# A change to a kernel

A Trainium2 kernel in raw Bass. Each change is traced through the code before it is run; then its result is given, and at the end why.

## The inputs

From the reference program:

~~~python
D_MODEL = 2048
BATCH = 1
SEQ = 256
DEPTH = 1
CHUNK = 64
D_HGRN = D_MODEL // 2
HGRN_HEAD_DIM = 128
HGRN_HEADS = D_HGRN // HGRN_HEAD_DIM
D_POOL = D_MODEL - D_HGRN
POOL_WINDOWS = (2, 4, 8, 16)
N_POOL_GROUPS = len(POOL_WINDOWS)
POOL_GROUP_DIM = D_POOL // N_POOL_GROUPS
D_IN = 4 * D_HGRN + D_POOL
D_FF = 5632
RMS_EPS = 1e-6
kernel_name = "hymba_style_hgrn2_pool_macaron_block"
_drawn_inputs = setup_inputs
def setup_inputs(seed: int = 0) -> dict:
    key = jax.random.key(seed)
    ks = jax.random.split(key, 20)
    n = jax.random.normal
    def gain(k, d):
        return 1.0 + 0.02 * n(k, (DEPTH, d), jnp.float32)
    return {
        "x": n(ks[0], (BATCH, SEQ, D_MODEL), jnp.float32),
        "ffn1_pre_g": gain(ks[1], D_MODEL),
        "ffn1_w_gate": n(ks[2], (DEPTH, D_MODEL, D_FF), jnp.float32) * D_MODEL ** -0.5,
        "ffn1_w_up": n(ks[3], (DEPTH, D_MODEL, D_FF), jnp.float32) * D_MODEL ** -0.5,
        "ffn1_w_down": n(ks[4], (DEPTH, D_FF, D_MODEL), jnp.float32) * D_FF ** -0.5,
        "ffn1_post_g": gain(ks[5], D_MODEL),
        "mix_pre_g": gain(ks[6], D_MODEL),
        "w_in": n(ks[7], (DEPTH, D_MODEL, D_IN), jnp.float32) * D_MODEL ** -0.5,
        "hgrn_lb_logits": n(ks[8], (DEPTH + 1, D_HGRN), jnp.float32),
        "hgrn_g_norm": gain(ks[9], HGRN_HEAD_DIM),
        "w_pool": n(ks[10], (DEPTH, N_POOL_GROUPS, POOL_GROUP_DIM, POOL_GROUP_DIM), jnp.float32) * POOL_GROUP_DIM ** -0.5,
        "pool_scale": gain(ks[11], D_POOL),
        "w_out": n(ks[12], (DEPTH, D_MODEL, D_MODEL), jnp.float32) * D_MODEL ** -0.5,
        "mix_post_g": gain(ks[13], D_MODEL),
        "ffn2_pre_g": gain(ks[14], D_MODEL),
        "ffn2_w_gate": n(ks[15], (DEPTH, D_MODEL, D_FF), jnp.float32) * D_MODEL ** -0.5,
        "ffn2_w_up": n(ks[16], (DEPTH, D_MODEL, D_FF), jnp.float32) * D_MODEL ** -0.5,
        "ffn2_w_down": n(ks[17], (DEPTH, D_FF, D_MODEL), jnp.float32) * D_FF ** -0.5,
        "ffn2_post_g": gain(ks[18], D_MODEL),
    }
def setup_inputs(seed=0):
    import zlib
    import numpy as np
    out = dict(_drawn_inputs(seed))
    spreads = {}
    factors = {'ffn1_pre_g': 3.28,
     'ffn1_post_g': 4.731,
     'hgrn_g_norm': 24.148,
     'pool_scale': 18.369,
     'mix_post_g': 10.977,
     'ffn2_pre_g': 18.521,
     'ffn2_post_g': 35.168}
    for name, (base, spread) in spreads.items():
        noise = np.random.default_rng([zlib.crc32(name.encode()), seed]).standard_normal(out[name].shape)
        drawn = base * np.exp(spread * noise) if base else spread * noise
        out[name] = __import__('jax').numpy.asarray(drawn.astype(out[name].dtype))
    for name, factor in factors.items():
        out[name] = (out[name] * factor).astype(out[name].dtype)
    return out
~~~

## The kernel

This version passes the check below. Parts that the changes do not touch are left out, as marked.

~~~python
import concourse.bass as bass
from concourse import mybir
from concourse.alu_op_type import AluOpType as ALU
from contextlib import ExitStack
P = 128
SEQ, D, FF = 256, 2048, 5632
TOK = SEQ // P
KC = D // P
FC = FF // P
NT = 512
FTILES = FF // NT
DN = D // NT
DH = D // 2
HEADS = DH // P
INTILES = 5 * DH // NT
WINDOWS = (2, 4, 8, 16)
WMAX = max(WINDOWS)
EPS = 1e-6
LEVELS = (1, 2, 4, 8, 16, 32, 64)
RING = 8
AHEAD = 5
SPLIT = 4
UNITS = {1: ((0, 0), (0, 1), (1, 0), (1, 1), (0, 2), (1, 2), (0, 3), (1, 3)),
         2: ((0, 0), (1, 0), (0, 1), (1, 1), (0, 2), (1, 2), (0, 3), (1, 3))}
XCOLS = ((0, 256), (256, 512), (512, 1024), (1024, 1536), (1536, 2048))
NS = 6
PLAIN = KC // 2 - NS
UP = 16 + 2 * PLAIN * (FTILES - 1)
NQ = NS * (FTILES - 1)
U1 = 0
D1 = U1 + UP
IN = D1 + 2 * FC
OUT = IN + 8 * INTILES
U2 = OUT + 2 * KC
D2 = U2 + UP
END = D2 + 2 * FC
RING_ORDER = (6, 5, 2, 3, 7, 0, 1, 4)
def slot(g):
    for b, d in ((U1, D1), (U2, D2)):
        if b + 16 <= g < d:
            return (g - b) % 2
        if b + RING <= g < b + 16:
            return (2, 3, 0, 1, 4, 2, 0, 1)[g - b - RING]
        if b <= g < b + RING:
            return RING_ORDER[g - b]
    return RING_ORDER[(g - (D2 if g >= D2 else D1)) % RING]
LOADS, FREED = [], []
for _g in range(END):
    _same = [i for i in range(_g) if slot(i) == slot(_g)]
    LOADS.append(len(_same) + 1)
    FREED.append(_same[-1] + 1 if _same else 0)
def area(q):
    return (q + 1) % 3
T2, T4, T3, T1, B22, B11, B21 = range(7)
G_FFN1, G_MIX, G_FFN2, LB0, LB1, PSC = 0, 16, 32, 48, 56, 64
VROWS = 72
VEARLY = G_MIX
TB = (4, 5, 6)
JUNK = 7
def build(nc, x_d, g1pre_d, w1g_d, w1u_d, w1d_d, g1post_d, mixpre_d, win_d, lb_d, gnorm_d,
          wpool_d, psc_d, wout_d, mixpost_d, g2pre_d, w2g_d, w2u_d, w2d_d, g2post_d, out_d):
# ... lines 62 to 64 left out
    ACT = mybir.ActivationFunctionType
    AX = mybir.AxisListType
    K = 1024
    base = (nc.sbuf_base + 63) // 64 * 64
    def at(name, kib, shape, dt=f32):
        return nc.alloc_sbuf_tensor_at(name, shape, dt, offset=base + int(kib * K))
    raw = at("raw", 0, [P, RING, 1024])
    wlo = at("wlo", 0, [P, RING, 1024], f32r)
    whi = at("whi", 32, [P, RING, 1024], f32r)
# ... lines 74 to 83 left out
    U = [at(f"U{n}", kib, [P, NT]) for n, kib in enumerate((144, 146, 30, 62))]
# ... lines 85 to 91 left out
    h_d = [nc.dram_tensor(f"gated{f}", (FTILES, P, TOK * NT), f32, kind="Internal").ap() for f in range(2)]
# ... lines 93 to 111 left out
    T = at("T", 64, [P, HEADS, SEQ])
# ... lines 113 to 121 left out
    S = at("S", 124, [P, HEADS, 3 * P])
# ... lines 123 to 125 left out
    with ExitStack() as ctx:
        ps = [ctx.enter_context(nc.psum_tensor(f"ps{i}", [P, NT], f32)) for i in range(8)]
        def sem(name):
            return ctx.enter_context(nc.semaphore(name))
        raw_in = [sem(f"raw_in{i}") for i in range(RING)]
        s_in = [sem("s_in_0"), sem("s_in_1")]
        s_t, s_bhi, s_blo, s_thi, s_tlo = (sem(n) for n in ("s_t", "s_bhi", "s_blo", "s_thi", "s_tlo"))
        sf_ok, sfhi_ok, sprep_ok = sem("sf_ok"), sem("sfhi_ok"), sem("sprep_ok")
        p_done, p1_ok, post_ok = sem("p_done"), sem("p1_ok"), sem("post_ok")
        h_st = [sem("h_st_0"), sem("h_st_1")]
        h_in = [sem("h_in_first"), sem("h_in_odd"), sem("h_in_even")]
        hi_ready, lo_ready = sem("hi_ready"), sem("lo_ready")
        w_used = sem("w_used")
        x_in = [sem(f"x_in{i}") for i in range(len(XCOLS))]
        vec_in, vrest_in, gain_in, mixw_in = sem("vec_in"), sem("vrest_in"), sem("gain_in"), sem("mixw_in")
        ident_ok, consts_ok = sem("ident_ok"), sem("consts_ok")
        vcol_tr, vcol_ok = sem("vcol_tr"), sem("vcol_ok")
        silu_ok, h_ok = sem("silu_ok"), sem("h_ok")
        h_tr, h_hi, h_lo = sem("h_tr"), sem("h_hi"), sem("h_lo")
        y_done, y_free, y_sq = sem("y_done"), sem("y_free"), sem("y_sq")
        ms_ok, r_ok = sem("ms_ok"), sem("r_ok")
        xn_ok, x_sq = sem("xn_ok"), sem("x_sq")
        x_tr, x_hi, x_lo = sem("x_tr"), sem("x_hi"), sem("x_lo")
        u_tr, u_hi, u_lo = sem("u_tr"), sem("u_hi"), sem("u_lo")
        dv, gp = sem("dv"), sem("gp")
        nat_ok, in_tr, in_ev, fk_ok = sem("nat_ok"), sem("in_tr"), sem("in_ev"), sem("fk_ok")
        lb_in, lb_exp = sem("lb_in"), sem("lb_exp")
        lev_ready, lev_done, s_last = sem("lev_ready"), sem("lev_done"), sem("s_last")
        o_done, o_sq, hms_ok, hr_ok, orn_ok = (sem(n) for n in ("o_done", "o_sq", "hms_ok", "hr_ok", "orn_ok"))
        pool_mm, pool_ev, wp_mm, yp_hi, yp_lo = (sem(n) for n in ("pool_mm", "pool_ev", "wp_mm", "yp_hi", "yp_lo"))
        yrec_ok, yr_tr, yr_hi, yr_lo = (sem(n) for n in ("yrec_ok", "yr_tr", "yr_hi", "yr_lo"))
# ... lines 157 to 162 left out
        def flat(ap):
            return ap.rearrange("p a b -> p (a b)")
        def block_sum(ap, part):
            return ap[:, part].rearrange("p a b c -> p (a b c)")
        def stored(f, u):
            return 16 * ((6, 5)[u % 2] * f + u // 2 + 1)
        def back(u):
            return 0 if u == 0 else 2 - u % 2
        def landed(f, u):
            return 16 * (f + 1 if u == 0 else 5 * f + (u + 1) // 2)
        @block.sync
        def _(sp):
            def load(g, src):
                if FREED[g]:
                    sp.wait_ge(w_used, FREED[g])
                dst = raw[:, slot(g), :]
                if src.shape[1] == 2:
                    dst = dst.rearrange("p (c f) -> p c f", c=2)
                sp.dma_start(dst, src).then_inc(raw_in[slot(g)], 16)
            def up(b, w):
                f = 0 if b == U1 else 1
                rows = [m[0].rearrange("(c p) f -> p c f", p=P) for m in w]
                def part(m, pair, j):
                    return rows[m][:, 2 * pair:2 * pair + 2, j * NT:(j + 1) * NT]
                def plain(j, i):
                    for m in range(2):
                        load(b + 16 + 2 * PLAIN * (j - 1) + 2 * i + m, part(m, NS + i, j))
                def sums(j, s):
                    q = NS * (j - 1) + s
                    dst = stg[q % 2]
                    if q >= 2:
                        sp.wait_ge(s_t, NQ * f + q - 1)
                        sp.wait_ge(s_blo, NQ * f + q - 1)
                    else:
                        sp.wait_ge(w_used, b + 5)
                    sp.dma_start(dst[:, 0:2, :], part(1, s, j)).then_inc(s_in[q % 2], 16)
                    sp.dma_start(dst[:, 2:4, :], part(0, s, j)).then_inc(s_in[q % 2], 16)
# ... lines 200 to 220 left out
            def store_h(f, u):
                sp.wait_ge(h_ok, 2 * (FTILES * f + u + 1))
                sp.dma_start(h_d[f][u], flat(gated_h[u % 2][:])).then_inc(h_st[u % 2], 16)
            def load_h(f, u):
                sp.wait_ge(h_st[u % 2], stored(f, u))
                if u >= 3:
                    sp.wait_ge(h_tr, 2 * (FTILES * f + u - 1))
                sp.dma_start(flat(h_back[back(u)][:]), h_d[f][u]).then_inc(h_in[back(u)], 16)
# ... lines 229 to 252 left out
            def load_x(n):
                cols = slice(*XCOLS[n])
                sp.dma_start(x[:, :, cols], xv[:, :, cols]).then_inc(x_in[n], 16)
# ... lines 256 to 273 left out
        def _(pool):
            count = [0]
            def link(ins):
                count[0] += 1
                ins.then_inc(gp, 1)
                pool.wait_ge(gp, count[0])
            link(nc.gpsimd.memset(ident[:], 0.0))
            nc.gpsimd.affine_select(out=ident[:], in_=ident[:], compare_op=ALU.not_equal, fill=1.0, base=0,
                                    pattern=[[-1, P]], channel_multiplier=1).then_inc(ident_ok, 1)
            link(nc.gpsimd.memset(mhalf[:], -0.5))
            def inv_root(n, k, t0=0, t1=TOK):
                pool.wait_ge(ms_ok, n)
                nc.gpsimd.tensor_tensor(rr[:, k, t0:t1], ms[:, k, t0:t1], mhalf[:, t0:t1], ALU.pow).then_inc(r_ok, 1)
            def load_gain(b, gain):
                pool.wait_ge(w_used, b)
                pool.dma_start(gpost[:], gain[0:1, :].broadcast_to([P, D])).then_inc(gain_in, 16)
            def token_sums(f, part):
                if f:
                    pool.wait_ge(u_lo, (23, 28)[part])
                else:
                    pool.wait_ge(x_lo, 3 * part + 3)
                k0 = 6 * part
                if part:
                    pool.wait_ge(gp, count[0])
                link(nc.gpsimd.tensor_tensor(xf[:].rearrange("p n c t -> p (n c) t"), xT_hi[:, k0:k0 + 6, :].bitcast(f32),
                                             xT_lo[:, k0:k0 + 6, :].bitcast(f32), ALU.add))
                a11, a12, a21, a22 = (xf[:, :, c, t * P:(t + 1) * P] for t in range(TOK) for c in range(2))
                link(nc.gpsimd.tensor_tensor(Sf[:, part, 0], a21, a22, ALU.add))
                link(nc.gpsimd.tensor_tensor(Sf[:, part, 1], Sf[:, part, 0], a11, ALU.subtract))
                nc.gpsimd.tensor_tensor(Sf[:, part, 2], a21, a11, ALU.subtract)
                link(nc.gpsimd.tensor_tensor(Sf[:, part, 3], a12, Sf[:, part, 1], ALU.subtract))
                nc.gpsimd.sem_inc(sf_ok, 1)
            def weight_sums(f, q):
                w, r = sraw[area(q)], stg[q % 2]
                pool.wait_ge(s_in[q % 2], 32 * (NQ // 2 * f + q // 2 + 1))
                if q >= 3:
                    pool.wait_ge(p_done, 7 * (NQ * f + q - 2))
                elif q == 1:
                    pool.wait_ge(w_used, (U2 if f else U1) + 14)
                link(nc.gpsimd.tensor_tensor(w[:, T3:T1 + 1, :], r[:, 0:1, :].broadcast_to([P, 2, NT]),
                                             r[:, 1:3, :], ALU.subtract))
                link(nc.gpsimd.tensor_tensor(w[:, T2, :], r[:, 1, :], w[:, T1, :], ALU.subtract))
                nc.gpsimd.tensor_tensor(w[:, T4, :], r[:, 3, :], w[:, T2, :], ALU.subtract).then_inc(s_t, 1)
            token_sums(0, 0)
            token_sums(0, 1)
            weight_sums(0, 0)
            inv_root(1, 0)
            for q in range(1, NQ):
                weight_sums(0, q)
            load_gain(D1, g1post_d)
            inv_root(2, 1, 0, 1)
            inv_root(3, 1, 1, 2)
            pool.wait_ge(w_used, IN)
            pool.dma_start(gn_sb[:], gnorm_d[0:1, :].broadcast_to([P, P])).then_inc(mixw_in, 16)
            pool.dma_start(wp_sb[:], wpool_d[0].rearrange("g (c p) d -> p (g c) d", p=P)).then_inc(mixw_in, 16)
            inv_root(4, 2)
            for wi, w in enumerate(WINDOWS):
                link(nc.gpsimd.memset(band[:, wi, :], 1.0 / w))
                for t in range(w - 1):
                    link(nc.gpsimd.memset(band[:, wi, t:t + 1], 1.0 / (t + 1)))
                for c0, n in ((0, SEQ), (SEQ, P)):
                    b = band[:, wi, c0:c0 + n]
                    link(nc.gpsimd.affine_select(out=b, in_=b, compare_op=ALU.is_ge, fill=0.0, base=0,
                                                 pattern=[[1, n]], channel_multiplier=-1))
                    link(nc.gpsimd.affine_select(out=b, in_=b, compare_op=ALU.is_ge, fill=0.0, base=w - 1,
                                                 pattern=[[-1, n]], channel_multiplier=1))
                    link(nc.gpsimd.tensor_tensor(b[:, 0:P], b[:, 0:P], ident[:], ALU.subtract))
            for li, m in enumerate(LEVELS):
                link(nc.gpsimd.memset(mask[:, li, :], 1.0))
                n = P // (2 * m)
                for blk in range(2):
                    v = mask[:, li, 64 * blk:64 * blk + 64].rearrange("p (j m) -> p j m", m=m)
                    link(nc.gpsimd.affine_select(out=v, in_=v, compare_op=ALU.is_ge, fill=0.0, base=0,
                                                 pattern=[[-2 * m, n], [0, m]], channel_multiplier=1))
                    ins = nc.gpsimd.affine_select(out=v, in_=v, compare_op=ALU.is_ge, fill=0.0, base=m - 1,
                                                  pattern=[[2 * m, n], [0, m]], channel_multiplier=-1)
                    if li < len(LEVELS) - 1 or blk == 0:
                        link(ins)
            ins.then_inc(consts_ok, 1)
            pool.wait_ge(hms_ok, 1)
            nc.gpsimd.tensor_tensor(flat(hrr[:]), flat(hms[:]), mhalf[:], ALU.pow).then_inc(hr_ok, 1)
            load_gain(OUT, mixpost_d)
            inv_root(5, 3, 0, 1)
            inv_root(6, 3, 1, 2)
            token_sums(1, 0)
            token_sums(1, 1)
            weight_sums(1, 0)
            inv_root(7, 4)
            for q in range(1, NQ):
                weight_sums(1, q)
            load_gain(D2, g2post_d)
            inv_root(8, 5, 0, 1)
            inv_root(9, 5, 1, 2)
        @block.scalar
        def _(act):
            def hi(g):
                if g >= END:
                    return
                act.wait_ge(raw_in[slot(g)], 16 * LOADS[g])
                nc.scalar.activation(whi[:, slot(g), :], raw[:, slot(g), :], ACT.Copy).then_inc(hi_ready, 1)
            def plain_hi(b, j, i):
                for m in range(2):
                    hi(b + 16 + 2 * PLAIN * (j - 1) + 2 * i + m)
            def block_hi(f, j, s):
                q = NS * (j - 1) + s
                act.wait_ge(s_in[q % 2], 32 * (NQ // 2 * f + q // 2 + 1))
                if q >= 3:
                    act.wait_ge(p_done, 7 * (NQ * f + q - 2))
                elif q == 1:
                    act.wait_ge(w_used, (U2 if f else U1) + 14)
                nc.scalar.activation(flat(shi[area(q)][:, B22:B21 + 1, :]), flat(stg[q % 2][:, 1:4, :]),
                                     ACT.Copy).then_inc(s_bhi, 1)
            def sum_hi(f, j, s):
                q = NS * (j - 1) + s
                act.wait_ge(s_t, NQ * f + q + 1)
                nc.scalar.activation(flat(shi[area(q)][:, T2:T1 + 1, :]), flat(sraw[area(q)][:, T2:T1 + 1, :]),
                                     ACT.Copy).then_inc(s_thi, 1)
            def token_sums_hi(f, part):
                act.wait_ge(sf_ok, 2 * f + part + 1)
                nc.scalar.activation(block_sum(S_hi, part), block_sum(Sf, part), ACT.Copy).then_inc(sfhi_ok, 1)
            squares = {x_sq: 0, y_sq: 0}
            before = []
            def square(dst, src, signal):
                if before:
                    act.wait_ge(*before[-1])
                squares[signal] += 1
                before.append((signal, squares[signal]))
                nc.scalar.activation(ps[JUNK][:], src, ACT.Square, accum_out=dst).then_inc(signal, 1)
            def x_hi_part(step, g0, s):
                act.wait_ge(x_tr, 8 * step + s + 1)
                for c in range(2):
                    k = 2 * s + c
                    ins = nc.scalar.activation(xT_hi[:, k, :], ps[TB[s % 3]][:, c * SEQ:(c + 1) * SEQ],
                                               ACT.Copy, scale=vcol[:, g0 + k:g0 + k + 1])
                ins.then_inc(x_hi, 1)
            def x_square(n):
                for t in range(TOK):
                    square(ss[:, 0, t, n:n + 1], x[:, t, n * NT:(n + 1) * NT], x_sq)
            def unit_square(k, step, u):
                t, n = UNITS[step][u]
                act.wait_ge(xn_ok, 8 * (step - 1) + u + 1)
                square(ss[:, k, t, n:n + 1], x[:, t, n * NT:(n + 1) * NT], x_sq)
            def unit_hi(step, g0, u):
                t, n = UNITS[step][u]
                act.wait_ge(u_tr, 8 * (step - 1) + u + 1)
                act.wait_ge(xn_ok, 8 * (step - 1) + {0: 3 - step, 4: 6, 6: 8}.get(u, u + 1))
                for c in range(4):
                    k = 4 * n + c
                    ins = nc.scalar.activation(xT_hi[:, k, t * P:(t + 1) * P], ps[TB[u % 3]][:, c * P:(c + 1) * P],
                                               ACT.Copy, scale=vcol[:, g0 + k:g0 + k + 1])
                ins.then_inc(u_hi, 1)
            def hidden_hi(f, u):
                if u == 0:
                    act.wait_ge(p_done, 7 * NQ * (f + 1))
                    act.wait_ge(post_ok, 8 * (FTILES - 1) * (f + 1))
                for c in range(2):
                    act.wait_ge(h_tr, 2 * (FTILES * f + u) + 1 + c)
                    nc.scalar.activation(flat(hT_hi[:, 4 * u + 2 * c:4 * u + 2 * c + 2, :]), ps[4 + c][:],
                                         ACT.Copy).then_inc(h_hi, 1)
            def silu(b, j):
                f, k = (0, 0) if b == U1 else (1, 4)
                act.wait_ge(w_used, b + 16 + 2 * PLAIN * j - 1)
                if j == 0:
                    act.wait_ge(r_ok, 7 if f else 1)
                if j >= 2:
                    act.wait_ge(h_st[j % 2], stored(f, j - 2))
                for t in range(TOK):
                    nc.scalar.activation(gated_h[j % 2][:, t, :], ps[t][:], ACT.Silu,
                                         scale=rr[:, k, t:t + 1]).then_inc(silu_ok, 1)
# ... lines 443 to 469 left out
            def up_tile(b, j):
# ... lines 471 to 486 left out
                else:
                    block_hi(f, j + 1, 0)
                act.wait_ge(p_done, 7 * (NQ * f + NS * j - 1) + 1)
                act.wait_ge(post_ok, 8 * pp)
                nc.scalar.activation(U[0][:], ps[4][:], ACT.Copy).then_inc(p1_ok, 1)
                if last:
# ... lines 493 to 504 left out
            def up(b):
                first_tile(b)
                for j in range(1, FTILES):
                    up_tile(b, j)
            def y_square(k, i, t, n):
                square(ss[:, k, t, 2 * i + n:2 * i + n + 1], ps[2 * n + t][:], y_sq)
            def pair_middle(k, d, b):
                act.wait_ge(y_done, 4 * d + 1)
                y_square(k, 0, 0, 0)
                y_square(k, 0, 1, 0)
                act.wait_ge(w_used, b)
                y_square(k, 0, 0, 1)
                y_square(k, 0, 1, 1)
                hi(b + AHEAD - 1)
            def pair_last(k, d, b, between):
                hi(b + 1)
                for t in range(TOK):
                    for n in range(2):
                        if t and n:
                            act.wait_ge(w_used, b)
                        else:
                            act.wait_ge(y_done, 4 * d + 2 + 2 * t + n)
                        y_square(k, 1, t, n)
                        between(t, n)
            def to_mixer(k, b, g0):
                def between(t, n):
                    if (t, n) == (0, 1):
                        hi(b + 2)
                    if (t, n) == (1, 0):
                        unit_hi(1, g0, 0)
                        hi(b + 3)
# ... lines 536 to 557 left out
                def between(t, n):
                    if (t, n) == (0, 1):
                        hi(b + 2)
                    if (t, n) == (1, 0):
                        unit_hi(2, g0, 0)
                        hi(b + 3)
# ... lines 564 to 580 left out
            def down(b, d, k):
                for i in range(2):
                    for h in range(FC - 1 if i == 0 else FC - SPLIT):
                        hi(b + FC * i + h + AHEAD)
                        if i == 0 and h % 4 == 2 and h // 4 + 1 < FTILES:
                            hidden_hi(0 if b == D1 else 1, h // 4 + 1)
                    if i == 0:
                        pair_middle(k, d, b + FC)
# ... lines 589 to 598 left out
            for p in range(SPLIT, 8 * INTILES):
# ... lines 600 to 634 left out
                if h == 7:
                    act.wait_ge(w_used, IN + 8 * t + 8)
                    if t == 0:
                        act.wait_ge(r_ok, 4)
# ... lines 639 to 662 left out
        def _(dve):
            count = [0]
            V = nc.vector
            def link(ins):
                count[0] += 1
                ins.then_inc(dv, 1)
                dve.wait_ge(dv, count[0])
            def lo(g):
                if g >= END:
                    return
                dve.wait_ge(hi_ready, g + 1)
                V.tensor_tensor(wlo[:, slot(g), :], raw[:, slot(g), :],
                                whi[:, slot(g), :].bitcast(f32), ALU.subtract).then_inc(lo_ready, 1)
            def plain_lo(b, j, i):
                for m in range(2):
                    lo(b + 16 + 2 * PLAIN * (j - 1) + 2 * i + m)
            def block_lo(f, j, s):
                q = NS * (j - 1) + s
                dve.wait_ge(s_bhi, NQ * f + q + 1)
                V.tensor_tensor(flat(slo[area(q)][:, B22:B21 + 1, :]), flat(stg[q % 2][:, 1:4, :]),
                                flat(shi[area(q)][:, B22:B21 + 1, :]).bitcast(f32), ALU.subtract).then_inc(s_blo, 1)
            def sum_lo(f, j, s):
                q = NS * (j - 1) + s
                dve.wait_ge(s_thi, NQ * f + q + 1)
                V.tensor_tensor(flat(slo[area(q)][:, T2:T1 + 1, :]), flat(sraw[area(q)][:, T2:T1 + 1, :]),
                                flat(shi[area(q)][:, T2:T1 + 1, :]).bitcast(f32), ALU.subtract).then_inc(s_tlo, 1)
            def token_sums_lo(f, part):
                dve.wait_ge(sfhi_ok, 2 * f + part + 1)
                V.tensor_tensor(block_sum(S_lo, part), block_sum(Sf, part), block_sum(S_hi, part).bitcast(f32),
                                ALU.subtract).then_inc(sprep_ok, 1)
            def x_lo_part(step, g0, s):
                dve.wait_ge(x_hi, 8 * step + s + 1)
                for c in range(2):
                    k = 2 * s + c
                    ins = V.scalar_tensor_tensor(out=xT_lo[:, k, :], in0=ps[TB[s % 3]][:, c * SEQ:(c + 1) * SEQ],
                                                 scalar=vcol[:, g0 + k:g0 + k + 1], in1=xT_hi[:, k, :].bitcast(f32),
                                                 op0=ALU.mult, op1=ALU.subtract)
                ins.then_inc(x_lo, 1)
            def unit_lo(step, g0, u):
                t, n = UNITS[step][u]
                dve.wait_ge(u_hi, 8 * (step - 1) + u + 1)
                for c in range(4):
                    k = 4 * n + c
                    ins = V.scalar_tensor_tensor(out=xT_lo[:, k, t * P:(t + 1) * P], in0=ps[TB[u % 3]][:, c * P:(c + 1) * P],
                                                 scalar=vcol[:, g0 + k:g0 + k + 1],
                                                 in1=xT_hi[:, k, t * P:(t + 1) * P].bitcast(f32),
                                                 op0=ALU.mult, op1=ALU.subtract)
                    if c % 2:
                        ins.then_inc(u_lo, 1)
            def mean_square(k, signal, n, t0=0, t1=TOK, over=1.0):
                dve.wait_ge(signal, n)
                link(V.tensor_reduce(out=ms[:, k, t0:t1], in_=ss[:, k, t0:t1, :], op=ALU.add, axis=AX.X))
                V.tensor_scalar(ms[:, k, t0:t1], ms[:, k, t0:t1], over / D, over * EPS,
                                ALU.mult, ALU.add).then_inc(ms_ok, 1)
            def hidden_lo(f, u):
                for c in range(2):
                    dve.wait_ge(h_hi, 2 * (FTILES * f + u) + 1 + c)
                    V.tensor_tensor(flat(hT_lo[:, 4 * u + 2 * c:4 * u + 2 * c + 2, :]), ps[4 + c][:],
                                    flat(hT_hi[:, 4 * u + 2 * c:4 * u + 2 * c + 2, :]).bitcast(f32),
                                    ALU.subtract).then_inc(h_lo, 1)
            def gated(b, j):
                f, k = (0, 0) if b == U1 else (1, 4)
                dve.wait_ge(w_used, b + 16 + 2 * PLAIN * j)
                for t in range(TOK):
                    dve.wait_ge(silu_ok, 2 * (FTILES * f + j) + t + 1)
                    h = gated_h[j % 2][:, t, :]
                    V.scalar_tensor_tensor(out=h, in0=ps[2 + t][:], scalar=rr[:, k, t:t + 1], in1=h, op0=ALU.mult, op1=ALU.mult).then_inc(h_ok, 1)
            def combine(f, j):
                pp = (FTILES - 1) * f + j - 1
                def add(out, a, b, products, after=None):
                    dve.wait_ge(p_done, 7 * (NQ * f + NS * j - 1) + products)
                    if after is not None:
                        dve.wait_ge(post_ok, 8 * pp + after)
                    V.tensor_tensor(out[:], a[:], b[:], ALU.add).then_inc(post_ok, 1)
                dve.wait_ge(p1_ok, pp + 1)
                add(U[1], ps[6], U[0], 2)
                add(ps[0], ps[0], U[0], 3)
# ... lines 740 to 770 left out
            def up_tile(b, j):
                f = 0 if b == U1 else 1
                last = j == FTILES - 1
                if j > 1:
                    gated(b, j - 1)
                block_lo(f, j, 2)
                sum_lo(f, j, 2)
                block_lo(f, j, 3)
                plain_lo(b, j, 0)
                block_lo(f, j, 4)
                sum_lo(f, j, 3)
                block_lo(f, j, 5)
                sum_lo(f, j, 4)
                sum_lo(f, j, 5)
                lo(b + 16 + 2 * PLAIN * j - 2)
                if not last:
                    block_lo(f, j + 1, 0)
                lo(b + 16 + 2 * PLAIN * j - 1)
                if last:
                    lo(b + UP)
                combine(f, j)
                if last:
                    lo(b + UP + 1)
                    hidden_lo(f, 0)
                    gated(b, j)
                    lo(b + UP + 2)
                    lo(b + UP + 3)
                    lo(b + UP + 4)
                else:
                    sum_lo(f, j + 1, 0)
                    block_lo(f, j + 1, 1)
                    sum_lo(f, j + 1, 1)
            def up(b):
                first_tile(b)
                for j in range(1, FTILES):
                    up_tile(b, j)
            def y_gain(d, i, t, n):
                c = 2 * i + n
                V.tensor_tensor(yg[d][t, c][:], ps[2 * n + t][:], gpost[:, c * NT:(c + 1) * NT],
                                ALU.mult).then_inc(y_free, 1)
            def pair_middle(d, b):
                for n in range(2):
                    for t in range(TOK):
                        dve.wait_ge(y_sq, 8 * d + 2 * n + t + 1)
                        y_gain(d, 0, t, n)
                lo(b + AHEAD - 1)
            def last_gain(d, t, n):
                dve.wait_ge(y_sq, 8 * d + 5 + 2 * t + n)
                y_gain(d, 1, t, n)
            def token_root(d, k, t):
                mean_square(k, y_sq, 8 * d + 6 + 2 * t, t, t + 1, 1.0 if d == 1 else 4.0)
            def residual(d, k, t, n):
                xt = x[:, t, n * NT:(n + 1) * NT]
                V.scalar_tensor_tensor(out=xt, in0=yg[d][t, n][:], scalar=rr[:, k, t:t + 1], in1=xt,
                                       op0=ALU.mult, op1=ALU.add).then_inc(xn_ok, 1)
            def to_mixer(k, b, g0):
                def unit(u):
                    residual(0, k, *UNITS[1][u])
# ... lines 829 to 863 left out
                def unit(u):
                    residual(1, k, *UNITS[2][u])
# ... lines 866 to 897 left out
            def tail(d, k):
                last_gain(d, 0, 0)
                for t in range(TOK):
                    token_root(d, k, t)
                    last_gain(d, t, 1)
                    dve.wait_ge(y_free, 8 * d + 6 + 2 * t)
                    dve.wait_ge(r_ok, 3 * d + 2 + t)
                    for n in range(DN):
                        residual(d, k, t, n)
                    if t == 0:
                        last_gain(d, 1, 0)
            def down(b, d):
                for i in range(2):
                    for h in range(FC - 1 if i == 0 else FC - SPLIT):
                        lo(b + FC * i + h + AHEAD)
                        if i == 0 and h % 4 == 2 and h // 4 + 1 < FTILES:
                            hidden_lo(0 if b == D1 else 1, h // 4 + 1)
                    if i == 0:
                        dve.wait_ge(gain_in, 16 * (d + 1))
                        pair_middle(d, b + FC)
# ... lines 918 to 924 left out
            def level_pairs(tensor, m):
                return flat(tensor[:]).rearrange("p (g two m) -> p g two m", two=2, m=m)
            def take_level(li):
                m = LEVELS[li]
                dve.wait_ge(lev_done, li + 2)
                for c in range(2):
                    for q in range(4):
                        h = 4 * c + q
                        dst = S[:, h, 0:SEQ].rearrange("p (g two m) -> p g two m", two=2, m=m)[:, :, 1, :]
                        msk = mask[:, li, :].rearrange("p (g m) -> p g m", m=m).bitcast(i32)
                        V.copy_predicated(dst, msk, ps[6 + c][:, P * q:P * (q + 1)].rearrange("p (g m) -> p g m", m=m))
            def next_level(li):
                m = LEVELS[li]
                q, k, f = level_pairs(qP, m), level_pairs(kR, m), level_pairs(T, m)
                n = 1024 // m
                whole = [f[:, :, side, m - 1:m].broadcast_to([P, n, m]) for side in range(2)]
                V.tensor_tensor(q[:, :, 1, :], q[:, :, 1, :], whole[0], ALU.mult)
                ins = V.tensor_tensor(k[:, :, 0, :], k[:, :, 0, :], whole[1], ALU.mult)
                if li < len(LEVELS) - 1:
                    link(ins)
                    ins = V.tensor_tensor(f[:, :, 1, m - 1:m], f[:, :, 1, m - 1:m], f[:, :, 0, m - 1:m], ALU.mult)
                link(ins)
            for p in range(SPLIT, 8 * INTILES):
                t, h = p // 8, p % 8
                if p == 7:
                    l0, l1, tmp, lb, omlb, rec = (lbt[:, n, :] for n in range(6))
                    link(V.tensor_tensor(tmp, vcol[:, LB0:LB0 + 8], vcol[:, LB1:LB1 + 8], ALU.max))
                    V.tensor_tensor(l0, vcol[:, LB0:LB0 + 8], tmp, ALU.subtract)
                    V.tensor_tensor(l1, vcol[:, LB1:LB1 + 8], tmp, ALU.subtract).then_inc(lb_in, 1)
                if p == 8:
                    mean_square(2, x_sq, TOK * DN * 2)
# ... lines 956 to 1025 left out
            for i in range(2):
                for h in range(KC):
                    if i == 0 and h in (0, 4):
                        for c in range(2):
                            dve.wait_ge(yr_hi, h // 2 + c + 1)
                            V.tensor_tensor(flat(yT_lo[:, h + 2 * c:h + 2 * c + 2, :]), ps[4 + h // 2 + c][:],
                                            flat(yT_hi[:, h + 2 * c:h + 2 * c + 2, :]).bitcast(f32),
                                            ALU.subtract).then_inc(yr_lo, 1)
                    if h < (KC - 1 if i == 0 else KC - SPLIT):
                        lo(OUT + KC * i + h + AHEAD)
                if i == 0:
                    dve.wait_ge(gain_in, 32)
                    pair_middle(1, OUT + KC)
            to_ffn2(3, U2, G_FFN2)
            up(U2)
            down(D2, 2)
            tail(2, 5)
        @block.tensor
        def _(pe):
            mm = nc.tensor.matmul
            def three(bank, a_hi, a_lo, s, c0, start, stop, skip=False):
                mm(bank, a_hi, whi[:, s, c0:c0 + NT], start=start, stop=False, skip_group_check=skip)
                mm(bank, a_hi, wlo[:, s, c0:c0 + NT], start=False, stop=False, skip_group_check=skip)
                return mm(bank, a_lo, whi[:, s, c0:c0 + NT], start=False, stop=stop, skip_group_check=skip)
            def narrow_half(g, n, banks):
                pe.wait_ge(lo_ready, g + 1)
                for c in range(2):
                    k = 2 * n + c
                    for t in range(TOK):
                        ins = three(banks[t][:], xT_hi[:, k, t * P:(t + 1) * P], xT_lo[:, k, t * P:(t + 1) * P],
                                    slot(g), c * NT, k == 0, k == KC - 1)
                ins.then_inc(w_used, 1)
            def wide(g, n, t, k, a_hi, a_lo, start=False, stop=False):
                return three(ps[2 * n + t][:], a_hi[:, k, t * P:(t + 1) * P], a_lo[:, k, t * P:(t + 1) * P],
                             slot(g), n * NT, start, stop)
            def wide_start(b, order, a_hi, a_lo, ready):
                for n in range(2):
                    ready(n)
                    for h in range(2):
                        if n == 0:
                            pe.wait_ge(lo_ready, b + h + 1)
                        for t in range(TOK):
                            ins = wide(b + h, n, t, order[h], a_hi, a_lo, start=h == 0)
                        if n:
                            ins.then_inc(w_used, 1)
            def wide_halves(b, order, a_hi, a_lo, before, h0, h1):
                for h in range(h0, h1):
                    before(h)
                    pe.wait_ge(lo_ready, b + h + 1)
                    for n in range(2):
                        for t in range(TOK):
                            ins = wide(b + h, n, t, order[h], a_hi, a_lo)
                    ins.then_inc(w_used, 1)
            def wide_end(b, order, a_hi, a_lo):
                last = len(order) - 1
                pe.wait_ge(lo_ready, b + last + 1)
                for n in range(2):
                    for h in (last - 1, last):
                        for t in range(TOK):
                            ins = wide(b + h, n, t, order[h], a_hi, a_lo, stop=h == last)
                        if n:
                            ins.then_inc(w_used, 1)
                    if n == 0:
                        ins.then_inc(y_done, 1)
            def wide_split(b, order, a_hi, a_lo, between=None):
                last = len(order) - 1
                for t in range(TOK):
                    for n in range(2):
                        for h in range(last - SPLIT + 1, last + 1):
                            if between and t and n and h == last - SPLIT + 2:
                                between()
                            if not t and not n:
                                pe.wait_ge(lo_ready, b + h + 1)
                            ins = wide(b + h, n, t, order[h], a_hi, a_lo, stop=h == last)
                            if t and n:
                                ins.then_inc(w_used, 1)
                        if not (t and n):
                            ins.then_inc(y_done, 1)
            def transpose_unit(step, u):
                t, n = UNITS[step][u]
                pe.wait_ge(xn_ok, 8 * (step - 1) + u + 1)
                if 8 * (step - 1) + u >= 3:
                    pe.wait_ge(u_lo, 16 * (step - 1) + 2 * (u - 2))
                for c in range(4):
                    k = 4 * n + c
                    ins = nc.tensor.transpose(ps[TB[u % 3]][:, c * P:(c + 1) * P], x[:, t, k * P:(k + 1) * P], ident[:])
                ins.then_inc(u_tr, 1)
            def first_halves():
                transpose_unit(1, 1)
                for t in range(TOK):
                    pe.wait_ge(y_free, 5 + 2 * t)
                    for h in range(SPLIT):
                        if (t, h) in ((0, 3), (1, 0), (1, 1), (1, 2)):
                            transpose_unit(1, (h + 3) if t else 2)
                        pe.wait_ge(u_lo, 4 * t + h + 1)
                        if t == 0:
                            pe.wait_ge(lo_ready, IN + h + 1)
                        for c in range(2):
                            k = 2 * h + c
                            ins = three(ps[t][:], xT_hi[:, k, t * P:(t + 1) * P], xT_lo[:, k, t * P:(t + 1) * P],
                                        slot(IN + h), c * NT, k == 0, False)
                        if t:
                            ins.then_inc(w_used, 1)
            def rest_of_units(h):
                if h == SPLIT:
                    transpose_unit(1, 6)
                if h == SPLIT + 1:
                    transpose_unit(1, 7)
                pe.wait_ge(u_lo, 4 * (h // 2) + 3 + h % 2)
            def both_first_halves(b):
                for t in range(TOK):
                    for h in range(SPLIT):
                        i, m = h // 2, h % 2
                        if (t, h) in ((0, 3), (1, 1), (1, 3)):
                            transpose_unit(2, 1 + 2 * t - (h == 1))
                        if i == 0:
                            pe.wait_ge(y_free, 13 + 2 * t + m)
                        if m == 0:
                            pe.wait_ge(u_lo, 16 + 2 * t + i + 1)
                        if t == 0:
                            pe.wait_ge(lo_ready, b + h + 1)
                        for c in range(2):
                            k = 2 * i + c
                            ins = three(ps[2 * m + t][:], xT_hi[:, k, t * P:(t + 1) * P], xT_lo[:, k, t * P:(t + 1) * P],
                                        slot(b + h), c * NT, k == 0, False)
                        if t:
                            ins.then_inc(w_used, 1)
            def transpose_x(s):
                if s in (0, 1, 2, 4, 6):
                    pe.wait_ge(x_in[s if s < 2 else s // 2 + 1], 16)
                if s >= 3:
                    pe.wait_ge(x_lo, s - 2)
                for c in range(2):
                    k = 2 * s + c
                    for t in range(TOK):
                        ins = nc.tensor.transpose(ps[TB[s % 3]][:, c * SEQ + t * P:c * SEQ + (t + 1) * P],
                                                  x[:, t, k * P:(k + 1) * P], ident[:])
                ins.then_inc(x_tr, 1)
            def keep_busy(n):
                for _ in range(n):
                    nc.tensor.transpose(ps[JUNK][:, 0:P], ident[:], ident[:])
            def transpose_tile(src, c0, banks, signal, each):
                for c in range(2):
                    for q in range(2):
                        for t in range(TOK):
                            n = c0 + P * (2 * c + q)
                            ins = nc.tensor.transpose(ps[banks[c]][:, q * SEQ + t * P:q * SEQ + (t + 1) * P],
                                                      src[:, t, n:n + P], ident[:])
                    if each or c:
                        ins.then_inc(signal, 1)
            def hidden(f, u):
                pe.wait_ge(h_in[back(u)], landed(f, u))
                if u:
                    pe.wait_ge(h_lo, 2 * (FTILES * f + u))
                transpose_tile(h_back[back(u)], 0, (4, 5), h_tr, True)
# ... lines 1181 to 1234 left out
                else:
                    for n in (1, 6, 2, 7, 5, 4, 3):
                        product(n, q, False).then_inc(p_done, 1)
            def plain(b, j, i):
                f = 0 if b == U1 else 1
                pp = (FTILES - 1) * f + j - 1
                last = i == PLAIN - 1
                for m in range(2):
                    g = b + 16 + 2 * PLAIN * (j - 1) + 2 * i + m
                    pe.wait_ge(lo_ready, g + 1)
                    for t in range(TOK):
                        fresh = i == 0 and (m, t) == (1, 1)
                        if fresh:
                            pe.wait_ge(h_ok, 2 * (FTILES * f + j))
                        if last:
                            pe.wait_ge(post_ok, 8 * pp + (2, 5, 7, 8)[2 * m + t])
                        for c in range(2):
                            k = 2 * (NS + i) + c
                            ins = three(ps[2 * m + t][:], xT_hi[:, k, t * P:(t + 1) * P], xT_lo[:, k, t * P:(t + 1) * P],
                                        slot(g), c * NT, fresh and c == 0, c == 1 and (last or fresh), True)
                    ins.then_inc(w_used, 1)
                    if last and m == 0 and j == FTILES - 1:
                        pe.wait_ge(post_ok, 8 * pp + 6)
                        hidden(f, 0)
            def up(b):
                f = 0 if b == U1 else 1
                first_tile(b)
                for j in range(1, FTILES):
                    for s in range(3):
                        products(f, j, s)
                    plain(b, j, 0)
                    for s in range(3, NS):
                        products(f, j, s)
                    plain(b, j, 1)
            def second_pair(d, b):
                return lambda n: pe.wait_ge(y_free, 8 * d + 2 + 2 * n)
            def down(b, d, last):
                f = 0 if b == D1 else 1
                order = list(range(FC))
                pe.wait_ge(h_lo, 2 * FTILES * f + 2)
                def ready(n):
                    pe.wait_ge((silu_ok, h_ok)[n], 2 * FTILES * (f + 1))
                def before(h):
                    if h % 4 == 2 and h // 4 + 1 < FTILES:
                        hidden(f, h // 4 + 1)
                    if h % 4 == 0:
                        pe.wait_ge(h_lo, 2 * (FTILES * f + h // 4 + 1))
# ... lines 1282 to 1367 left out
            def ready_first(n):
                pe.wait_ge(nat_ok, 18 + 2 * n)
            def before_first(h):
                if h == 3:
                    pe.wait_ge(yrec_ok, 4)
                    transpose_tile(orn, NT, (6, 7), yr_tr, False)
                if h in (8, 12):
                    pe.wait_ge(yr_lo, 2 * (h // 4 - 1))
# ... lines 1376 to 1384 left out
_INS = ["x", "ffn1_pre_g", "ffn1_w_gate", "ffn1_w_up", "ffn1_w_down", "ffn1_post_g", "mix_pre_g", "w_in",
        "hgrn_lb_logits", "hgrn_g_norm", "w_pool", "pool_scale", "w_out", "mix_post_g", "ffn2_pre_g",
        "ffn2_w_gate", "ffn2_w_up", "ffn2_w_down", "ffn2_post_g"]
_OUTS = [((1, SEQ, D), "float32")]
def kernel(**inputs):
# ... lines 1390 to 1395 left out
    for name in _INS:
        a = _np.ascontiguousarray(inputs[name])
        arrays[f"in_{name}_dram"] = a
        args.append(nc.dram_tensor(f"in_{name}_dram", a.shape, _mybir.dt.from_np(a.dtype), kind="ExternalInput").ap())
    for i, (shape, dtype) in enumerate(_OUTS):
        dt = _mybir.dt.from_np(_np.dtype(dtype))
        args.append(nc.dram_tensor(f"out_{i}_dram", shape, dt, kind="ExternalOutput").ap())
# ... lines 1403 to 1406 left out
~~~

## The check

Each version is built for the chip and then run in the instruction-level simulator with its race detector on. The run must end, and the outputs must be finite and agree with the reference within bounds. A version can fail by a data race, a semaphore race, a deadlock, NaN or inf, wrong values, a read of memory that it has not written, or a refusal by the build. The simulator fills memory that was never written with NaN and refuses most reads of bytes that still belong to an earlier tile. The race detector takes semaphore waits and drains, with what follows from them, as order. Queue order serves between TensorE's matmuls and transposes, except in the row-tile case below; on another engine it does not order a compute instruction's write after an earlier compute instruction's read, whatever the distance. It also counts as data races, when nothing orders them, two engines on one PSUM bank and 32-partition quadrant, reads included; two matmuls from different row tiles of one tiling mode into one bank and quadrant; and two Pool instructions in which different Q7 cores both read or both write the same 16 partitions, the cores being counted from each operand's start partition. A wait on an engine's compute instruction covers its earlier compute instructions. Most reads of SBUF or PSUM bytes last written under another tensor's name are refused, padding included.

## Change 1, to the kernel above

~~~diff
--- before.py
+++ after.py
@@ -2,6 +2,7 @@
 from concourse import mybir
 from concourse.alu_op_type import AluOpType as ALU
 from contextlib import ExitStack
+import itertools
 P = 128
 SEQ, D, FF = 256, 2048, 5632
 TOK = SEQ // P
@@ -49,6 +50,9 @@
     _same = [i for i in range(_g) if slot(i) == slot(_g)]
     LOADS.append(len(_same) + 1)
     FREED.append(_same[-1] + 1 if _same else 0)
+def by_pool(g):
+    return any(b + 16 <= g < d and (g - b) % (2 * PLAIN) == 2 for b, d in ((U1, D1), (U2, D2)))
+LO = list(itertools.accumulate(int(not by_pool(g)) for g in range(END)))
 def area(q):
     return (q + 1) % 3
 T2, T4, T3, T1, B22, B11, B21 = range(7)
@@ -134,7 +138,7 @@
         p_done, p1_ok, post_ok = sem("p_done"), sem("p1_ok"), sem("post_ok")
         h_st = [sem("h_st_0"), sem("h_st_1")]
         h_in = [sem("h_in_first"), sem("h_in_odd"), sem("h_in_even")]
-        hi_ready, lo_ready = sem("hi_ready"), sem("lo_ready")
+        hi_ready, lo_ready, pool_lo = sem("hi_ready"), sem("lo_ready"), sem("pool_lo")
         w_used = sem("w_used")
         x_in = [sem(f"x_in{i}") for i in range(len(XCOLS))]
         vec_in, vrest_in, gain_in, mixw_in = sem("vec_in"), sem("vrest_in"), sem("gain_in"), sem("mixw_in")
@@ -314,12 +318,19 @@
                                              r[:, 1:3, :], ALU.subtract))
                 link(nc.gpsimd.tensor_tensor(w[:, T2, :], r[:, 1, :], w[:, T1, :], ALU.subtract))
                 nc.gpsimd.tensor_tensor(w[:, T4, :], r[:, 3, :], w[:, T2, :], ALU.subtract).then_inc(s_t, 1)
+            def plain_lo(b, j):
+                g = b + 16 + 2 * PLAIN * j - 2
+                pool.wait_ge(hi_ready, g + 1)
+                nc.gpsimd.tensor_tensor(wlo[:, slot(g), :], raw[:, slot(g), :],
+                                        whi[:, slot(g), :].bitcast(f32), ALU.subtract).then_inc(pool_lo, 1)
             token_sums(0, 0)
             token_sums(0, 1)
             weight_sums(0, 0)
             inv_root(1, 0)
             for q in range(1, NQ):
                 weight_sums(0, q)
+                if q % NS == NS - 1:
+                    plain_lo(U1, q // NS + 1)
             load_gain(D1, g1post_d)
             inv_root(2, 1, 0, 1)
             inv_root(3, 1, 1, 2)
@@ -361,6 +372,8 @@
             inv_root(7, 4)
             for q in range(1, NQ):
                 weight_sums(1, q)
+                if q % NS == NS - 1:
+                    plain_lo(U2, q // NS + 1)
             load_gain(D2, g2post_d)
             inv_root(8, 5, 0, 1)
             inv_root(9, 5, 1, 2)
@@ -782,7 +795,6 @@
                 block_lo(f, j, 5)
                 sum_lo(f, j, 4)
                 sum_lo(f, j, 5)
-                lo(b + 16 + 2 * PLAIN * j - 2)
                 if not last:
                     block_lo(f, j + 1, 0)
                 lo(b + 16 + 2 * PLAIN * j - 1)
@@ -1048,7 +1060,7 @@
                 mm(bank, a_hi, wlo[:, s, c0:c0 + NT], start=False, stop=False, skip_group_check=skip)
                 return mm(bank, a_lo, whi[:, s, c0:c0 + NT], start=False, stop=stop, skip_group_check=skip)
             def narrow_half(g, n, banks):
-                pe.wait_ge(lo_ready, g + 1)
+                pe.wait_ge(lo_ready, LO[g])
                 for c in range(2):
                     k = 2 * n + c
                     for t in range(TOK):
@@ -1063,7 +1075,7 @@
                     ready(n)
                     for h in range(2):
                         if n == 0:
-                            pe.wait_ge(lo_ready, b + h + 1)
+                            pe.wait_ge(lo_ready, LO[b + h])
                         for t in range(TOK):
                             ins = wide(b + h, n, t, order[h], a_hi, a_lo, start=h == 0)
                         if n:
@@ -1071,14 +1083,14 @@
             def wide_halves(b, order, a_hi, a_lo, before, h0, h1):
                 for h in range(h0, h1):
                     before(h)
-                    pe.wait_ge(lo_ready, b + h + 1)
+                    pe.wait_ge(lo_ready, LO[b + h])
                     for n in range(2):
                         for t in range(TOK):
                             ins = wide(b + h, n, t, order[h], a_hi, a_lo)
                     ins.then_inc(w_used, 1)
             def wide_end(b, order, a_hi, a_lo):
                 last = len(order) - 1
-                pe.wait_ge(lo_ready, b + last + 1)
+                pe.wait_ge(lo_ready, LO[b + last])
                 for n in range(2):
                     for h in (last - 1, last):
                         for t in range(TOK):
@@ -1095,7 +1107,7 @@
                             if between and t and n and h == last - SPLIT + 2:
                                 between()
                             if not t and not n:
-                                pe.wait_ge(lo_ready, b + h + 1)
+                                pe.wait_ge(lo_ready, LO[b + h])
                             ins = wide(b + h, n, t, order[h], a_hi, a_lo, stop=h == last)
                             if t and n:
                                 ins.then_inc(w_used, 1)
@@ -1119,7 +1131,7 @@
                             transpose_unit(1, (h + 3) if t else 2)
                         pe.wait_ge(u_lo, 4 * t + h + 1)
                         if t == 0:
-                            pe.wait_ge(lo_ready, IN + h + 1)
+                            pe.wait_ge(lo_ready, LO[IN + h])
                         for c in range(2):
                             k = 2 * h + c
                             ins = three(ps[t][:], xT_hi[:, k, t * P:(t + 1) * P], xT_lo[:, k, t * P:(t + 1) * P],
@@ -1143,7 +1155,7 @@
                         if m == 0:
                             pe.wait_ge(u_lo, 16 + 2 * t + i + 1)
                         if t == 0:
-                            pe.wait_ge(lo_ready, b + h + 1)
+                            pe.wait_ge(lo_ready, LO[b + h])
                         for c in range(2):
                             k = 2 * i + c
                             ins = three(ps[2 * m + t][:], xT_hi[:, k, t * P:(t + 1) * P], xT_lo[:, k, t * P:(t + 1) * P],
@@ -1241,7 +1253,10 @@
                 last = i == PLAIN - 1
                 for m in range(2):
                     g = b + 16 + 2 * PLAIN * (j - 1) + 2 * i + m
-                    pe.wait_ge(lo_ready, g + 1)
+                    if by_pool(g):
+                        pe.wait_ge(pool_lo, pp + 1)
+                    else:
+                        pe.wait_ge(lo_ready, LO[g])
                     for t in range(TOK):
                         fresh = i == 0 and (m, t) == (1, 1)
                         if fresh:
~~~

### Trace

**Step 1. Hunks in order.**
- Import of `itertools`.
- `by_pool(g)` marks some weight halves. `LO[g]` counts the halves up to g that are not marked.
- New semaphore `pool_lo`.
- Pool gets `plain_lo(b, j)`: it reads `raw` and `whi` at `slot(g)`, writes `wlo` at `slot(g)`, waits on `hi_ready` and increments `pool_lo`.
- Pool calls it when `q % NS == NS - 1`, in both feed-forward loops.
- Vector loses `lo(b + 16 + 2 * PLAIN * j - 2)` in `up_tile`.
- TensorE waits on `lo_ready` become `LO[...]` in `narrow_half`, `wide_start`, `wide_halves`, `wide_end`, `wide_split`, `first_halves` and `both_first_halves`. `plain` picks `pool_lo >= pp + 1` or `lo_ready >= LO[g]`.

**Step 2. Do the marked halves equal the removed ones?**
KC = 16, so PLAIN = 8 - 6 = 2, 2*PLAIN = 4, FTILES = 11, UP = 16 + 40 = 56 and NQ = 60. The removed call had g = b + 14 + 4j: offset 18 at j = 1, 34 at j = 5, 54 at j = 10. `by_pool` demands 16 <= g-b < 56 with remainder 2, giving offsets 18, 22, ..., 54. The sets match at ten per feed-forward. The Pool calls fire at q = 5, 11, ..., 59 with j = q // 6 + 1 = 1, ..., 10, so g agrees.

**Step 3. Are the `lo_ready` thresholds right?**
Vector calls `lo` in ascending g. In tile 1 it handles 16, 17 and 19. After 19 it has made 19 increments, and `LO[19]` is 20 - 1 = 19. For g = 17, `LO` is 18. At D1 = 56, `LO[56]` = 57 - 10 = 47, and Vector has made 57 - 10 increments after `lo(b + UP)`. In the second pass 10 more are subtracted progressively. Every printed TensorE wait on `lo_ready` is converted. Parts of `first_tile`, `products` and the mixer are left out and are not judged.

**Step 4. Does `pool_lo` match?**
`plain` waits for pp + 1 = 10f + j on a marked half (i = 1, m = 0). Pool's j-th call in pass f brings the count to 10f + j: 1 at the first, 5 at f = 0, j = 5, 20 at the last. Pool alone increments it, once per instruction, and nothing clears it. No other increment can satisfy the wait.

**Step 5. Could Pool overwrite `wlo` while TensorE still reads the previous half?**
Marked offsets are even, so `slot` is 0. The previous user is g-2, at i = 0, m = 0. `load` waits `w_used >= FREED[g]`, which is g-1; TensorE's `ins.then_inc(w_used, 1)` gives that after g-2. `hi(g)` then waits for `raw_in`, and Pool waits `hi_ready >= g + 1`. TensorE, DMA, ScalarE and Pool are chained by semaphores. The DMA count is a full multiple of 16, which the Trainium skill's "DMA: Bandwidth & Descriptors" page requires for landed data. That closes the write after read, and the write after Vector's `lo(g-2)` too, since TensorE waited for it.

**Step 6. Could the next user of slot 0 overtake Pool?**
For j < 10 it is g+2, whose load waits `w_used >= g + 1`. TensorE gives that increment only behind `pe.wait_ge(pool_lo, pp + 1)`. For offset 54 the next slot-0 half is D1+5 (`RING_ORDER[5]` is 0), with FREED = 55, the increment for half 54. ScalarE's rewrite of `whi` follows the load. Both neighbours are ordered.

**Step 7. Whose bytes does Pool read and write?**
`raw` and `wlo` are both placed at offset 0, so slot 0 of each is the same 4 KiB, and `whi` slot 0 starts at 32 KiB. The subtraction is in place, element on element, as Vector's was. `raw` bytes come from the DMA under `raw`, `whi` from ScalarE under `whi`; `wlo` is read by TensorE after being written as `wlo`. U[2] and U[3], at 30 and 62 KiB, lie in slot 7. No stale name or unwritten byte enters.

**Step 8. Pool neighbours.**
Before the call is the unlinked write of `w[:, T4, :]`, after it, except at q = 59, `weight_sums` for q+1 on `stg` and `sraw`. The passing layout needs slot 0 live while those areas are in use, so they are disjoint from it. Both instructions start at partition 0, so each Q7 core keeps its own 16 partitions, as the skill's GPSIMD page describes. `gp` counting is untouched because `plain_lo` does not call `link`.

**Step 9. Operand rules.**
All operands are SBUF, [128, 1024], 4-byte. Pool's printed outputs have declarations left out, so an `f32r` output on Pool may be a new combination. The Trainium skill does not say anything against it; its "GPSIMD Engine Reference" lists tensor_tensor as computing in fp32.

**Step 10. Can Pool's new wait close a cycle?**
At j = 1 Pool has finished q = 5 and waits for half b+18. That needs `w_used >= b+17`, so TensorE products q = 0..2 and half b+16. Pool has supplied those sums, and Vector runs `plain_lo(b, 1, 0)` in its usual place. Now q = 6 is delayed. Could SP stand at `sums` for q = 8, needing `s_t >= 7`, ahead of load b+18? That same call needs `s_blo >= 7`, and the earlier Vector order had `lo(b+18)` ahead of `block_lo(f, 2, 0)`. Such an SP order would have deadlocked already, so it is excluded. `sums` for q = 7 needs only `s_t >= 6`, already given. The same holds at a middle tile with 6j; at j = 10 no further sums exist before the tail.

ScalarE would block if `sum_hi(f, j+1, 0)` preceded `hi(g)`. Part of that `up_tile` is left out. The printed part has `block_hi(f, j + 1, 0)` and the U[0] copy, neither of which waits on a later `s_t`: q = 6j needs `s_t >= 6j - 1` through SP. No cycle shows.

**Step 11. Waits lost with the removed call.**
Vector's `hi_ready >= g + 1` went, but `lo(g + 1)` follows with `hi_ready >= g + 2`. `block_lo` has its own `s_bhi` wait. TensorE formerly learned of Vector's progress through `lo_ready >= g + 1`. In the last plain pair it still waits `post_ok >= 8 * pp + 2` before writing ps[0], then +5 for ps[1]. `combine` comes after all the tile's preceding Vector work, so the PSUM accesses keep their order.

**Step 12. Weighing.**
No fault was found. The riskiest access is Pool's in-place write of `wlo` slot 0; `pool.wait_ge(hi_ready, g + 1)` closes it behind and `pe.wait_ge(pool_lo, pp + 1)` ahead. What remains is the unprinted ScalarE order and the `f32r` output on Pool. The forecast is a pass.

Verdict before the run: it passes the check (chance of passing: 83 in 100).

### Result

The version passed the check. It also gave the right result on a Trainium2 chip.

## Why change 1 passed

A near version failed with a semaphore race:

~~~text
SemaphoreRace: DVE (I-5296) increments semaphore 127:lo_ready from 54 to 55 and is not ordered after PE (I-9173)'s wait for it >= 54, which can be met by DVE (I-5284) (incremented it to 54) and also by this update: on hardware the wait may pass after either.
~~~

From that version to this one (the hunks that bear on the fault; 8 others are left out):

~~~diff
--- before.py
+++ after.py
@@ -50,4 +51,7 @@
     LOADS.append(len(_same) + 1)
     FREED.append(_same[-1] + 1 if _same else 0)
+def by_pool(g):
+    return any(b + 16 <= g < d and (g - b) % (2 * PLAIN) == 2 for b, d in ((U1, D1), (U2, D2)))
+LO = list(itertools.accumulate(int(not by_pool(g)) for g in range(END)))
 def area(q):
     return (q + 1) % 3
@@ -792,6 +796,4 @@
                 sum_lo(f, j, 4)
                 sum_lo(f, j, 5)
-                dve.wait_ge(pool_lo, (FTILES - 1) * f + j)
-                V.sem_inc(lo_ready, 1)
                 if not last:
                     block_lo(f, j + 1, 0)
@@ -1252,5 +1254,8 @@
                 for m in range(2):
                     g = b + 16 + 2 * PLAIN * (j - 1) + 2 * i + m
-                    pe.wait_ge(lo_ready, g + 1)
+                    if by_pool(g):
+                        pe.wait_ge(pool_lo, pp + 1)
+                    else:
+                        pe.wait_ge(lo_ready, LO[g])
                     for t in range(TOK):
                         fresh = i == 0 and (m, t) == (1, 1)
~~~

The easiest place to break was `lo_ready`, which numbered every half on one counter. The version keeps it to increments attached to Vector's own subtractions. Halves done by Pool count on `pool_lo`: `.then_inc(pool_lo, 1)` is met by `pe.wait_ge(pool_lo, pp + 1)`, and `LO[g]` renumbers the rest.

The near version kept one count. Vector waited for `pool_lo`, then ran a bare `V.sem_inc(lo_ready, 1)`. Its message says the update from 54 to 55 is not ordered after a TensorE wait for 54, which I-5284 or this update can meet. Likely I-5284 is `lo` of half 53, I-9173 is `plain`'s wait for that half, and I-5296 is the bare increment for half 54 (offset 54, tile 10).

The wait on `pool_lo` orders the bare increment neither after TensorE's wait nor after I-5284's increment; either order would do. Half 54's load needs only `w_used >= 53`, so half 52 done, not half 53's wait passed.

The rule comes from the message, with the Trainium skill's PSUM page as mechanism: a sequencer-only increment does not wait for earlier engine work to complete, whereas an attached one fires on its own instruction's completion. Why the message names 54 and no earlier tile is not visible in the printed lines.

A chip run of the near version: not run. This version gave the right result on a chip.

The trace in hindsight. The forecast was right.

Step 3 decided it by recounting `LO` (19 after half 19, 47 at half 56), with step 4: Pool alone increments `pool_lo`, reaching 10f + j. Steps 5 and 6 close slot 0 on both sides. The trace did not ask whether successive `lo_ready` increments stay ordered with TensorE's waits, the risk that the near version shows, so its reasons close that only in part.

Step 9's doubt about an `f32r` output on Pool is settled by the build and the chip result. Step 10's doubt about ScalarE's order rested on the partly left-out `up_tile`; the passing run settles it. Step 3 also left `first_tile`, `products` and the mixer unjudged.

To carry over. When part of one engine's work moves to another engine, check that each counter's increments stay attached to the instructions that do the work. A bare `sem_inc` standing in for the moved work can meet a wait meant for an earlier attached increment.
